# A change to a kernel

A Trainium2 kernel in raw Bass. Each change is traced through the code before it is run; then its result is given, and at the end why.

## The inputs

From the reference program:

~~~python
D_MODEL = 1024
BATCH = 1
SEQ = 1024
DEPTH = 1
DEC_BATCH = 8
DEC_SEQ = 16
PAST_LEN = 512
CHUNK = 64
N_META = 16
HEAD_DIM = 64
FOX_HEADS = 8
SWA_HEADS = 8
SWA_KV_HEADS = 2
WINDOW = 128
WINDOW_CHUNKS = WINDOW // CHUNK
SWA_BUF = min(WINDOW, PAST_LEN)
D_FF = 4 * D_MODEL
ROPE_THETA = 10000.0
Q_BLOCK = 128
EPS = 1e-6
FORGET_BIAS_INIT = 3.0
FOX_W = FOX_HEADS * HEAD_DIM
SWA_QW = SWA_HEADS * HEAD_DIM
SWA_KVW = SWA_KV_HEADS * HEAD_DIM
IN_SIZES = (FOX_W, FOX_W, FOX_W, FOX_HEADS, SWA_QW, SWA_KVW, SWA_KVW, D_MODEL, D_MODEL)
D_IN = sum(IN_SIZES)
kernel_name = "fox_swa_sink_meta_streaming_encoder_step"
_drawn_inputs = setup_inputs
def setup_inputs(seed: int = 0) -> dict:
    key = jax.random.key(seed)
    ks = jax.random.split(key, 20)
    nrm = lambda k, shape, scale: jax.random.normal(k, shape, jnp.float32) * scale
    return {
        'x_prompt': nrm(ks[0], (BATCH, SEQ, D_MODEL), 1.0),
        'x_sample': nrm(ks[1], (DEC_BATCH, DEC_SEQ, D_MODEL), 1.0),
        'cache_fox_k': nrm(ks[2], (DEPTH, DEC_BATCH, PAST_LEN, FOX_HEADS, HEAD_DIM), 1.0),
        'cache_fox_v': nrm(ks[3], (DEPTH, DEC_BATCH, PAST_LEN, FOX_HEADS, HEAD_DIM), 1.0),
        'cache_fox_logf': jax.nn.log_sigmoid(FORGET_BIAS_INIT + nrm(ks[4], (DEPTH, DEC_BATCH, PAST_LEN, FOX_HEADS), 1.0)),
        'cache_swa_k': nrm(ks[5], (DEPTH, DEC_BATCH, SWA_BUF, SWA_KV_HEADS, HEAD_DIM), 1.0),
        'cache_swa_v': nrm(ks[6], (DEPTH, DEC_BATCH, SWA_BUF, SWA_KV_HEADS, HEAD_DIM), 1.0),
        'meta_tokens': nrm(ks[7], (N_META, D_MODEL), 1.0),
        'w_in': nrm(ks[8], (DEPTH, D_MODEL, D_IN), D_MODEL ** -0.5),
        'b_forget': FORGET_BIAS_INIT + nrm(ks[9], (DEPTH, FOX_HEADS), 0.1),
        'attn_sinks': nrm(ks[10], (DEPTH, SWA_HEADS), 0.5),
        'w_o_fox': nrm(ks[11], (DEPTH, FOX_W, D_MODEL), FOX_W ** -0.5),
        'w_o_swa': nrm(ks[12], (DEPTH, SWA_QW, D_MODEL), SWA_QW ** -0.5),
        'w_out': nrm(ks[13], (DEPTH, D_MODEL, D_MODEL), D_MODEL ** -0.5),
        'g_pre_mix': 1.0 + nrm(ks[14], (DEPTH, D_MODEL), 0.05),
        'g_post_mix': 1.0 + nrm(ks[15], (DEPTH, D_MODEL), 0.05),
        'g_pre_mlp': 1.0 + nrm(ks[16], (DEPTH, D_MODEL), 0.05),
        'g_post_mlp': 1.0 + nrm(ks[17], (DEPTH, D_MODEL), 0.05),
        'w_up': nrm(ks[18], (DEPTH, D_MODEL, D_FF), D_MODEL ** -0.5),
        'w_down': nrm(ks[19], (DEPTH, D_FF, D_MODEL), D_FF ** -0.5),
    }
def setup_inputs(seed=0):
    import zlib
    import numpy as np
    out = dict(_drawn_inputs(seed))
    spreads = {}
    factors = {'attn_sinks': 8.0}
    for name, (base, spread) in spreads.items():
        noise = np.random.default_rng([zlib.crc32(name.encode()), seed]).standard_normal(out[name].shape)
        drawn = base * np.exp(spread * noise) if base else spread * noise
        out[name] = __import__('jax').numpy.asarray(drawn.astype(out[name].dtype))
    for name, factor in factors.items():
        out[name] = (out[name] * factor).astype(out[name].dtype)
    return out
~~~

## The kernel

This version passes the check below. Parts that the changes do not touch are left out, as marked.

~~~python
from contextlib import ExitStack
import concourse.bass as bass
from concourse import mybir
P = 128
F32 = mybir.dt.float32
F32R = mybir.dt.float32r
ALU = mybir.AluOpType
ACT = mybir.ActivationFunctionType
AX_X = mybir.AxisListType.X
D = 1024
KT = D // P
META, SEQ, STREAMS, NEW = 16, 1024, 8, 16
PAST, SBUF_WIN = 512, 128
SAMPLE = STREAMS * NEW
TOK = SEQ + SAMPLE
NT = META + TOK
KEYS = META + SEQ
S0 = KEYS
# ... lines 19 to 43 left out
SIDE = 16
# ... lines 45 to 52 left out
FOX_C = [6 + sum(len(fox_chunks(m % 8)) for m in range(n)) for n in range(SIDE + 1)]
FOX_R = [6 + sum(len(fox_rounds(m % 8)) for m in range(n)) for n in range(SIDE + 1)]
FC, FR = FOX_C[SIDE], FOX_R[SIDE]
# ... lines 56 to 61 left out
def layer(nc, I, O, scratch):
    o_scr, sig_scr, h_scr = scratch
    keep = ExitStack()
    with keep:
        def sb(name, shape, dt=F32, ctx=keep):
            return ctx.enter_context(nc.sbuf_tensor(name, shape, dt))
        def sem(name):
            return keep.enter_context(nc.semaphore(name))
# ... lines 70 to 84 left out
        small = sb("small", [P, 160])
        mx, nm, ssum, rinv = small[:, 0:12], small[:, 12:16], small[:, 16:24], small[:, 24:28]
        esink, sinkcur, bf = small[:, 28:32], small[:, 32:34], small[0:8, 34:35]
        sinkb, sinkrow = small[:, 36:44], small[:, 44:45]
        ssq, var, rv, rstd = small[:, 48:60], small[:, 60:72], small[:, 72:84], small[:, 84:96]
        nt1, nt2, ssq2 = small[:, 96:108], small[:, 108:120], small[:, 120:140]
        A = ExitStack()
        cst = sb("cst", [P, C_ALL], ctx=A)
        Xh = sb("Xh", [P, KT * NT], F32R, A)
        Xl = sb("Xl", [P, KT * NT], F32R, A)
        A1 = ExitStack()
        xt = [sb(f"xt{t}", [P, D], ctx=A1) for t in range(10)]
        gpre = sb("gpre", [P, D], ctx=A1)
        junk = sb("junk", [P, D], ctx=A1)
        A1.close()
        A2k = ExitStack()
        qTs = sb("qTs", [P, 4 * P], ctx=A2k)
        kTs = sb("kTs", [P, 4 * P], ctx=A2k)
        vTs = sb("vTs", [P, 4 * P], ctx=A2k)
        qbs = sb("qbs", [P, 4 * P], ctx=A2k)
        kbT = sb("kbT", [P, NT], ctx=A2k)
        vball = sb("vball", [P, 12 * P], ctx=A2k)
        vbs = sb("vbs", [P, P], ctx=A2k)
        lfq = sb("lfq", [8, NT], ctx=A2k)
# ... lines 109 to 122 stand in the diff
        selcur = sb("selcur", [8, 2 * P], ctx=A2)
# ... lines 124 to 144 stand in the diff
        A2k.close()
        A.close()
        Mk = ExitStack()
        Mh = sb("Mh", [P, KT * TOK], F32R, Mk)
        Ml = sb("Ml", [P, KT * TOK], F32R, Mk)
# ... lines 150 to 158 stand in the diff
        wol = sb("wol", [P, 8 * D], F32R, B2)
        gpost = sb("gpost", [P, D], ctx=B2)
        gmlp = sb("gmlp", [P, D], ctx=B2)
        xr = [sb(f"xr{s}", [P, D], ctx=B2) for s in range(2)]
        tb = [sb(f"tb{s}", [P, D], ctx=B2) for s in range(2)]
        jk = sb("jk", [P, D], ctx=B2)
        B2.close()
        B3 = ExitStack()
        Uh = sb("Uh", [P, GRP * TOK], F32R, B3)
        Ul = sb("Ul", [P, GRP * TOK], F32R, B3)
        yacc = sb("yacc", [P, TT * D], ctx=B3)
        dh = sb("dh", [P, GRP * D], F32R, B3)
        dl = sb("dl", [P, GRP * D], F32R, B3)
        B3.close()
        Mk.close()
        E1 = ExitStack()
        hend = sb("hend", [P, TT * D], ctx=E1)
        gend = sb("gend", [P, D], ctx=E1)
        jend = sb("jend", [P, D], ctx=E1)
        E1.close()
        Xh3 = Xh[:, :].rearrange("p (k n) -> p k n", k=KT)
        Xl3 = Xl[:, :].rearrange("p (k n) -> p k n", k=KT)
        Mh3 = Mh[:, :].rearrange("p (k n) -> p k n", k=KT)
        Ml3 = Ml[:, :].rearrange("p (k n) -> p k n", k=KT)
        Oh3 = Oh[:, :].rearrange("p (k n) -> p k n", k=KT)
        Ol3 = Ol[:, :].rearrange("p (k n) -> p k n", k=KT)
        raw_full = [sem(f"raw_full{s}") for s in range(2)]
        w_hi, w_lo = sem("w_hi"), sem("w_lo")
        gemm_done = sem("gemm_done")
        bank_free = [sem(f"bank_free{c}") for c in range(3)]
        tp_full = sem("tp_full")
        tp_free = [sem(f"tp_free{s}") for s in range(2)]
        sc_full, sc_free = sem("sc_full"), sem("sc_free")
        cst_in, cst_r = sem("cst_in"), sem("cst_r")
        x_in = [sem(f"x_in{t}") for t in range(10)]
        g_in, ssq_done, rstd_done, x_chain = sem("g_in"), sem("ssq_done"), sem("rstd_done"), sem("x_chain")
        sq_done, xs_done, x_hi, x_lo = sem("sq_done"), sem("xs_done"), sem("x_hi"), sem("x_lo")
        lf_chain, lf_act, lf_done, lf_out = sem("lf_chain"), sem("lf_act"), sem("lf_done"), sem("lf_out")
        zero_u, zero_s, y_zero, one_set = sem("zero_u"), sem("zero_s"), sem("y_zero"), sem("one_set")
        cur_copied, kv_out, tab_in = sem("cur_copied"), sem("kv_out"), sem("tab_in")
        nm_done, p_done, sum_inv, m_done = sem("nm_done"), sem("p_done"), sem("sum_inv"), sem("m_done")
        pv_done, o_done, o_out = sem("pv_done"), sem("o_done"), sem("o_out")
        es_done, tot_done = sem("es_done"), sem("tot_done")
        gate_1, sig_done, sig_out = sem("gate_1"), sem("sig_done"), sem("sig_out")
        rope_sh, rope_a, rope_b = sem("rope_sh"), sem("rope_a"), sem("rope_b")
        vb_done, kb_out = sem("vb_done"), sem("kb_out")
        swa_cur, q_moved, qk_moved = sem("swa_cur"), sem("q_moved"), sem("qk_moved")
# ... lines 206 to 212 stand in the diff
        g2_in, g3_in, rv_done = sem("g2_in"), sem("g3_in"), sem("rv_done")
        xr_in = [sem(f"xr_in{e}") for e in range(2)]
        dn_full, dn_free = sem("dn_full"), sem("dn_free")
        hT_full, hT_free, h_hi = sem("hT_full"), [sem(f"hT_free{e}") for e in range(2)], sem("h_hi")
        h_done, hn_done, sq_a, sq_b = sem("h_done"), sem("hn_done"), sem("sq_a"), sem("sq_b")
        h_out = [sem(f"h_out{e}") for e in range(2)]
        u_hi, u_sq, u_lo, d_hi, d_lo = sem("u_hi"), sem("u_sq"), sem("u_lo"), sem("d_hi"), sem("d_lo")
        yn_done, y_done, y_out = sem("yn_done"), [sem(f"y_done{e}") for e in range(2)], sem("y_out")
        def cols_of(w, c0, reg=None, step=0):
            v = w.rearrange("(k p) n -> p k n", p=P)
            cs_ = bass.ds(reg * step + c0, P) if step else slice(c0, c0 + P)
            return [(lambda d: d[:, 0:4, :], v[:, 0:4, cs_]), (lambda d: d[:, 4:8, :], v[:, 4:8, cs_])]
        def cols_qb(reg):
            v = I["w_in"].rearrange("(k p) n -> p k n", p=P)
            return [(lambda d, g=g: d[:, :, g * DH:(g + 1) * DH],
                     v[:, :, bass.ds(reg * DH + (COL_QB + g * 4 * DH), DH)]) for g in range(2)]
        def cols_gate(g0, reg=None, step=0):
            return cols_of(I["w_in"], COL_GA + g0 * P, reg, step * P)
        def load(sp, U, parts):
            if not isinstance(U.n, int) or U.n >= 2:
                sp.wait_ge(w_lo, U.n - 1)
            dst = raw[U.slot][:, :].rearrange("p (k n) -> p k n", k=KT)
            for part, src in parts:
# ... lines 236 to 261 left out
        def apart(eng):
            eng.wait_ge(cst_in, 32)
        def at(eng, x):
            return x if isinstance(x, int) else eng.snap(eng.to_reg(x))
        def gemm_wait(eng, U, c):
            eng.wait_ge(gemm_done, U.n * 3 + (c + 1))
# ... lines 268 to 273 left out
        def norm_sp(sp):
            sp.dma_start(ident[:, :], I["cst"][:, C_ID:C_ID + P]).then_inc(cst_in, 16)
            sp.dma_start(cst[:, :], I["cst"]).then_inc(cst_in, 16)
            for t in range(10):
                sp.dma_start(xt[t][0:XROWS[t], :], XSRC[t]).then_inc(x_in[t], 16)
# ... lines 279 to 288 left out
        def norm_act(act):
            act.wait_ge(x_chain, 1)
            for t in range(10):
                act.wait_ge(x_in[t], 16)
# ... lines 293 to 300 left out
            for t in range(10):
                n, c0 = XROWS[t], XCOL[t]
                for h in range(2):
                    act.wait_ge(tp_full, 2 * t + h + 1)
# ... lines 305 to 341 left out
        def norm_pe(pe):
            pe.wait_ge(cst_in, 32)
            for t in range(10):
# ... lines 345 to 351 left out
                for h in range(2):
# ... lines 353 to 357 left out
                    last.then_inc(tp_full, 1)
# ... lines 359 to 362 left out
        class Count:
            def __init__(self, b, per=0, it=0):
                self.slot = b % 2
                self.n = b + per * it if per else b
                self.half = b // 2 + (per // 2) * it if per else b // 2
        def later(base, d):
            return Count(base[0] + d, base[1], base[2])
        def positive(x):
            return not isinstance(x, int) or x > 0
        def round_fill(pe, R, blocks, n=P, m=P):
            if positive(R.half):
                pe.wait_ge(tp_free[R.slot], R.half)
            for j, src in enumerate(blocks):
                last = nc.tensor.transpose(four(tp[R.slot])[0:n, j, 0:m], src, ident[0:m, 0:m])
            last.then_inc(tp_full, 1)
        def round_read(eng, R):
            eng.wait_ge(tp_free[R.slot], R.half + 1)
        def rounds_read(eng, Rs):
            last = [(R.slot, at(eng, R.half + 1)) for R in list({R.slot: R for R in Rs}.values())]
            apart(eng)
            for slot, n in last:
                eng.wait_ge(tp_free[slot], n)
        def chunk_slot(pe, C):
            if positive(C.n) and not (isinstance(C.n, int) and C.n < 2):
                pe.wait_ge(sc_free, C.n - 1)
            return sc[C.slot]
        lz, le, lw_, ll, ld = (t[0:8, 0:NT] for t in (qcur, kcur, nB, nC, ktm))
# ... lines 390 to 393 left out
        def lf_dve(v):
# ... lines 395 to 410 left out
            nc.vector.memset(PT[0][0:8, 0:KEYS], 1.0).then_inc(lf_chain, 1)
            v.wait_ge(lf_chain, 8)
            nc.vector.tensor_tensor_scan(cum_lf[:, 0:KEYS], PT[0][0:8, 0:KEYS], lfq[:, 0:KEYS], 0.0,
# ... lines 414 to 419 left out
        def unit_read(eng, U):
            n = at(eng, U.n + 1)
            apart(eng)
            for c in range(3):
                eng.wait_ge(bank_free[c], n)
# ... lines 425 to 431 left out
        def kv_read(v, U, c, p, dst, first_round):
            if c == 0 and positive(p):
                v.wait_ge(cur_copied, p * 4)
                v.wait_ge(qk_moved, p * 2)
                v.wait_ge(tp_full, p * FR + (FOX_RB - FR + first_round + 3))
# ... lines 437 to 439 left out
        def gate_act(act, U, c, g):
            if c == 0 and positive(g):
                act.wait_ge(sig_out, g * 16)
# ... lines 443 to 451 left out
        def gate_store(sp, g):
            sp.wait_ge(sig_done, g * 3 + 3)
            dst = sig_scr[g * P:g * P + P, :] if isinstance(g, int) else sig_scr[bass.ds(g * P, P), :]
            sp.dma_start(dst, sig[:, :]).then_inc(sig_out, 16)
# ... lines 456 to 476 left out
        FOX_RB = NORM_R
        SWA_RB = FOX_RB + 4 * FR + 4
        SWA_CB = 4 * FC
        SAM_RB, SAM_CB = SWA_RB + 4 * SIDE, SWA_CB + 4 * SIDE
        class Fox:
            fox = True
            def __init__(self, p, it=None):
                self.p = p if it is None else it
                self.it = it
                self.N = self.p * SIDE
            def chunk(self, d):
                return Count(d, FC, self.it) if self.it is not None else Count(FC * self.p + d)
            def round(self, d):
                return Count(FOX_RB + d, FR, self.it) if self.it is not None else Count(FOX_RB + FR * self.p + d)
# ... lines 491 to 494 left out
            def blocks(self, n):
                h, i = divmod(n, 8)
                return [(k, P * j, vcur[0:k, P * j + DH * h:P * j + DH * h + DH])
                        for j, k in enumerate([P] * (i + 1) + [META])]
        class Swa:
            fox = False
            def __init__(self, r, it=None):
                self.p = r if it is None else it
                self.it = it
                self.N = self.p * SIDE + 4 * SIDE
            def chunk(self, d):
                return Count(SWA_CB + d, SIDE, self.it) if self.it is not None else Count(SWA_CB + SIDE * self.p + d)
            def round(self, d):
                return Count(SWA_RB + d, SIDE, self.it) if self.it is not None else Count(SWA_RB + SIDE * self.p + d)
# ... lines 509 to 519 left out
        def item_scores(pe, A_, n):
# ... lines 521 to 523 left out
            for C, a, b in A_.chunks(n):
                bank = chunk_slot(pe, C)
                if A_.fox:
                    diag = b == META + P * (i + 1)
                    last = nc.tensor.matmul(bank[:, 0:b - a], q_, kcur[hp, a:b], start=True, stop=not diag)
# ... lines 529 to 538 left out
        def item_max(v, A_, n):
            h, i = divmod(n, 8)
            ms, us, parts = 3 * (n % 4), u[n % 2], A_.chunks(n)
            full = [at(v, C.n + 1) for C, _, _ in parts]
# ... lines 543 to 546 left out
            v.wait_ge(tp_full, turned)
            if n == 0 and A_.fox:
                v.wait_ge(sc_free, ready)
            if n == 0 and not A_.fox:
                v.wait_ge(swa_cur, ready)
            for j, (C, a, b) in enumerate(parts):
# ... lines 553 to 555 left out
                bias = ckb[h][:, a:b] if A_.fox else cst[:, C_BAND0:C_BAND0 + b] if i == 0 else cst[:, C_BAND:C_BAND + b]
                init = -3e38 if A_.fox else sinkcur[:, h:h + 1]
                nc.vector.tensor_tensor_reduce(us[:, a:b], sc[C.slot][:, 0:b - a], bias, 1.0, init, ALU.subtract,
                                               ALU.max, mx[:, ms + j:ms + j + 1]).then_inc(sc_free, 1)
            v.wait_ge(sc_free, parts[-1][0].n + 1)
# ... lines 561 to 570 left out
        def item_inv(v, A_, n):
            s_ = slice(n % 4, n % 4 + 1)
            v.wait_ge(p_done, A_.N + (n + 1))
            if not A_.fox:
                t_ = slice(4 + n % 4, 5 + n % 4)
                v.wait_ge(es_done, A_.p * SIDE + (n + 1))
                nc.vector.tensor_tensor(ssum[:, t_], ssum[:, s_], esink[:, s_], ALU.add).then_inc(tot_done, 1)
                v.wait_ge(tot_done, A_.p * SIDE + (n + 1))
                s_ = t_
            nc.vector.reciprocal(rinv[:, n % 4:n % 4 + 1], ssum[:, s_]).then_inc(sum_inv, 1)
        def item_turn(pe, A_, n):
            pe.wait_ge(p_done, A_.N + (n + 1))
            bl = A_.blocks(n)
            for R, a, b in A_.rounds(n):
                round_fill(pe, R, [u[n % 2][:, c0:c0 + P] for _, c0, _ in bl[a:b]])
        def item_turned(act, A_, n):
            if positive(A_.N) or n >= 2:
                act.wait_ge(pv_done, A_.N + (n - 1))
            for R, a, b in A_.rounds(n):
                act.wait_ge(tp_full, R.n + 1)
                nc.scalar.activation(PT[n % 2][:, P * a:P * b], tp[R.slot][:, 0:P * (b - a)],
                                     ACT.Copy).then_inc(tp_free[R.slot], 1)
        def item_values(pe, A_, n):
            rounds_read(pe, [R for R, _, _ in A_.rounds(n)])
# ... lines 595 to 597 left out
            for j, (k, _, val) in enumerate(bl):
                last = nc.tensor.matmul(po[:, 0:DH], PT[n % 2][0:k, P * j:P * j + P], val,
                                        start=(j == 0), stop=(j == len(bl) - 1))
            last.then_inc(pv_done, 1)
        def item_out(v, A_, n):
            h, i = divmod(n, 8)
            v.wait_ge(pv_done, A_.N + (n + 1))
# ... lines 605 to 612 left out
        STEPS = SIDE + 3
# ... lines 614 to 616 left out
        def steps_pe(pe, A_, jobs):
            for s in range(STEPS):
                if 0 <= s - 2 < SIDE:
                    item_turn(pe, A_, s - 2)
                if s < SIDE:
# ... lines 622 to 624 left out
                if 0 <= s - 3 < SIDE:
                    item_values(pe, A_, s - 3)
        def steps_act(act, A_, jobs):
            for s in range(STEPS):
                if 0 <= s - 2 < SIDE:
                    item_turned(act, A_, s - 2)
                if s < SIDE:
# ... lines 632 to 634 left out
        def steps_dve(v, A_, jobs):
            for s in range(STEPS):
                if s < SIDE:
                    item_max(v, A_, s)
                if 0 <= s - 1 < SIDE:
                    item_inv(v, A_, s - 1)
                if 0 <= s - 3 < SIDE:
# ... lines 642 to 644 left out
        CKB = [(h, a, b) for h in range(2) for a, b in ((0, 400), (400, 912), (912, KEYS))]
# ... lines 646 to 675 left out
        def fox_turn_kv(pe, S, j):
# ... lines 677 to 679 left out
            round_fill(pe, S.A.round(j), [src[:, c0:c0 + P] for c0 in KVB[4 * (j % 3):4 * (j % 3) + 4]])
        def fox_setup_dve(v, S):
            A_ = S.A
            for U, src, dst in ((S.own[0], nA, qcur), (S.own[1], nB, kcur)):
                unit_read(v, U)
                nc.vector.tensor_copy(dst[:, :], src[:, :]).then_inc(qk_moved, 1)
            for m, (h, a, b) in enumerate(CKB):
                C = A_.chunk(m)
                v.wait_ge(sc_full, C.n + 1)
                nc.vector.tensor_copy(ckb[h][:, a:b], sc[C.slot][:, 0:b - a]).then_inc(sc_free, 1)
        def fox_setup_act(act, S):
            A_ = S.A
            if positive(A_.p):
                act.wait_ge(kv_out, A_.p * 96)
                act.wait_ge(pv_done, A_.N)
            act.wait_ge(lf_done, 1)
            for j in range(6):
                R = A_.round(j)
                dst = vcur if j < 3 else ktm
                w = P * len(KVB[4 * (j % 3):4 * (j % 3) + 4])
                act.wait_ge(tp_full, R.n + 1)
# ... lines 701 to 714 left out
        def fox_store_kv(sp, A_):
            for tm, first, p_out, s_out in ((vcur, 0, "fox_v_p", "fox_v_s"), (ktm, 3, "fox_k_p", "fox_k_s")):
                rounds_read(sp, [A_.round(first + j) for j in range(3)])
                full = part(O[p_out][0:SEQ, :], A_.p, P).rearrange("(j t) n -> t j n", t=P)
                sp.dma_start(full, tm[:, 0:SEQ].rearrange("t (j n) -> t j n", j=8)).then_inc(kv_out, 16)
                sp.dma_start(part(O[p_out][SEQ:KEYS, :], A_.p, P), tm[0:META, SEQ:SEQ + P]).then_inc(kv_out, 16)
                sp.dma_start(part(O[s_out], A_.p, P), tm[:, 9 * P:10 * P]).then_inc(kv_out, 16)
        opair3 = opair[:, :].rearrange("t (i n) -> t i n", i=8)
        def fox_store_o(sp, p):
            sp.wait_ge(o_done, p * SIDE + SIDE)
            sp.dma_start(part(o_scr, p, P).rearrange("(i t) n -> t i n", t=P), opair3).then_inc(o_out, 16)
        def swa_store_o(sp, r):
            sp.wait_ge(o_done, r * SIDE + 5 * SIDE)
            for g in range(2):
                sp.dma_start(part(o_scr, r, DH, FOX_W + g * 4 * DH).rearrange("(i t) n -> t i n", t=P),
# ... lines 730 to 751 left out
        def q_move(v, A_, r):
            ropes, scores = at(v, r * 3 + 5), at(v, A_.chunks(SIDE - 1)[-1][0].n + 1)
# ... lines 754 to 757 left out
        def fox_step_dve(v, S):
            fox_setup_dve(v, S)
            gate_dve(v, S.new[0], 0, S.p)
            def job(j, c):
                def run(e):
# ... lines 763 to 777 left out
                    else:
                        a, b = CHUNK_ALL[c]
                        e.wait_ge(kv_out, 4 * 96)
                        gemm_wait(e, S.new[2], c)
                        nc.vector.tensor_copy(ktm[:, a:b], gb[c][:, 0:b - a]).then_inc(bank_free[c], 1)
# ... lines 783 to 793 left out
        def fox_step_sp(sp, S, qb=None):
# ... lines 795 to 798 left out
            if S.last:
                sp.wait_ge(cur_copied, 4 * 4)
                sp.wait_ge(qk_moved, 4 * 2)
                sp.wait_ge(tp_full, S.A.round(6).n)
# ... lines 803 to 808 left out
        def swa_pre_pe(pe):
# ... lines 810 to 812 left out
            src = [ktm[:, c:c + P] for c in vcols] + [kbT[:, S0 - P:S0], kbT[:, S0:S0 + P]]
            for j in range(3):
                round_fill(pe, Count(SWA_RB - 4 + j), src[4 * j:4 * j + 4])
            R = Count(SWA_RB - 1)
# ... lines 817 to 819 left out
            last.then_inc(tp_full, 1)
        def swa_pre_act(act):
            for j in range(3):
                R = Count(SWA_RB - 4 + j)
                act.wait_ge(tp_full, R.n + 1)
                nc.scalar.activation(vball[:, 512 * j:512 * j + 512], tp[R.slot][:, :], ACT.Copy).then_inc(tp_free[R.slot], 1)
            R = Count(SWA_RB - 1)
            act.wait_ge(tp_full, R.n + 1)
            act.wait_ge(kv_out, 4 * 96)
            act.wait_ge(pv_done, 4 * SIDE)
            nc.scalar.activation(vcur[:, 0:80], tp[R.slot][:, 0:80], ACT.Copy).then_inc(tp_free[R.slot], 1)
        def swa_pre_pool(pool):
            unit_read(pool, Unit(U_PEEL + 2))
            nc.gpsimd.tensor_copy(vbs[:, :], ktm[:, S0:S0 + P]).then_inc(vb_done, 1)
        def swa_pre_sp(sp):
            for j in range(4):
                round_read(sp, Count(SWA_RB - 4 + j))
            for name, b in (("swa_v_p", 8), ("swa_v_s", 9), ("swa_k_p", 10), ("swa_k_s", 11)):
                sp.dma_start(O[name], vball[:, P * b:P * b + P]).then_inc(kb_out, 16)
            sp.dma_start(O["fox_f_p"][0:SEQ, :].rearrange("(j t) h -> t j h", t=P),
                         vcur[:, 0:64].rearrange("t (j h) -> t j h", j=8)).then_inc(kb_out, 16)
            sp.dma_start(O["fox_f_p"][SEQ:KEYS, :], vcur[0:META, 64:72]).then_inc(kb_out, 16)
            sp.dma_start(O["fox_f_s"], vcur[:, 72:80]).then_inc(kb_out, 16)
# ... lines 843 to 901 left out
        def swa_step_sp(sp, S, after=None):
# ... lines 903 to 907 left out
        SAM_ROUNDS = 10
# ... lines 909 to 913 left out
        clf4 = clf[:, :].rearrange("p (b t h) -> p b t h", b=STREAMS, t=4)
        osT3 = osT.rearrange("p (k n) -> p k n", k=8)
        class Sam:
            def __init__(self, it, e):
                self.b = it * 2 + e
                self.e, self.it = e, it
                self.U = Unit(U_SAM + e, 2, it)
                self.U = Unit(U_SAM + e, 2, it)
            def round(self, d):
                return Count(SAM_RB + SAM_ROUNDS * self.e + d, 2 * SAM_ROUNDS, self.it)
            def chunk(self, d):
                return Count(SAM_CB + 2 * self.e + d, 4, self.it)
# ... lines 926 to 928 left out
        def sam_caches(sp, S):
            e = S.e
            sp.wait_ge(sam_free, S.b + 1)
            for dst, src in ((kc, cfk), (vc, cfv)):
                sp.dma_start(dst[e][:, :].rearrange("p (t n) -> p t n", t=4),
                             src[bass.ds(S.b, 1), :, :, :].rearrange("o p t n -> p (o t) n")).then_inc(c_in[e], 16)
            for dst, src in ((kw, csk), (vw, csv)):
                sp.dma_start(dst[e][:, :], src[bass.ds(S.b, 1), :, :].rearrange("o p n -> p (o n)")
                             ).then_inc(c_in[e], 16)
            sp.dma_start(clf[:, 32 * e:32 * e + 32].rearrange("p (t h) -> p t h", t=4),
                         clg[bass.ds(S.b, 1), :, :, :].rearrange("o p t h -> p (o t) h")).then_inc(c_in[e], 16)
        def sam_sp(sp, it):
            for e in range(2):
                S = Sam(it, e)
                last = isinstance(it, int)
                load(sp, ahead(Unit(U_SAM + e, 2, it)), mix_parts(e) if last else cols_gate(10 + e, it, 2))
                if not (last and e):
                    sam_caches(sp, Sam(it, 1) if e == 0 else Sam(it + 1, 0))
                gate_store(sp, S.b + 8)
        def sam_pool(pool, it):
            for e in range(2):
                S = Sam(it, e)
# ... lines 951 to 957 left out
                qz3 = qz[:, :].rearrange("p (j n) -> p j n", j=4)
                qzs4 = qzs[:, :].rearrange("p (r g q) -> p r g q", r=4, g=2)
# ... lines 960 to 969 left out
        def sam_first_pe(pe, S):
            def turn_k(j):
                if j == 0:
                    pe.wait_ge(c_in[S.e], S.it * 80 + 80)
                round_fill(pe, S.round(j), [kc[S.e][:, 512 * t + P * j:512 * t + P * j + P] for t in range(4)])
            gemm(pe, S.U, 0, CHUNK_TOK[0], [lambda j=j: turn_k(j) for j in range(4)])
        def sam_rest_pe(pe, S, following):
                e, U = S.e, S.U
                def turn_f():
                    R = S.round(5)
                    pe.wait_ge(tp_free[R.slot], R.half)
                    for t in range(4):
                        last = nc.tensor.transpose(tp[R.slot][0:8, P * t:P * t + P], clf[:, 32 * e + 8 * t:32 * e + 8 * t + 8], ident[:, :])
                    last.then_inc(tp_full, 1)
                def turn_new(R, ks):
# ... lines 985 to 988 left out
                    last.then_inc(tp_full, 1)
                gemm(pe, U, 1, CHUNK_TOK[1], [lambda: round_fill(pe, S.round(4), [kw[e][:, :]]), turn_f,
# ... lines 991 to 996 left out
                for j in range(4):
                    last = nc.tensor.matmul(bank[:, :], qz[:, P * j:P * j + P], KcT[:, 512 * j:512 * j + 512],
# ... lines 999 to 1003 left out
                for j in range(4):
                    nc.tensor.matmul(bank[:, 0:NEW], qz[:, P * j:P * j + P], kvn[:, NEW * j:NEW * j + NEW],
                                     start=False, stop=(j == 3))
                for a, keys in ((32, kbT[:, 0:META]), (48, KwT[:, :]), (176, kvn[:, 8 * NEW:9 * NEW])):
                    last = nc.tensor.matmul(bank[:, a:a + keys.shape[1]], qzs[:, :], keys, start=True, stop=True)
# ... lines 1009 to 1011 left out
                round_fill(pe, S.round(8), [Ps[:, P * t:P * t + P] for t in range(4)])
                round_fill(pe, S.round(9), [Ps[:, 512:640], Pw[:, 0:P], Pw[:, META:META + P], Pw[:, META + P:META + 2 * P]])
# ... lines 1014 to 1016 left out
                pe.wait_ge(o_done, S.b * 6 + 8 * SIDE)
                for j in range(4):
                    for t in range(4):
                        nc.tensor.matmul(po[:, 32 * j:32 * j + 32], vc[e][:, 512 * t + P * j:512 * t + P * j + P],
# ... lines 1021 to 1024 left out
                nc.tensor.matmul(po[:, P:2 * P], vw[e][:, :], PTs[:, 6 * P:7 * P], start=False, stop=False)
                nc.tensor.matmul(po[:, P:2 * P], vn[:, 4 * P:5 * P], PTs[0:NEW, 7 * P:8 * P],
                                 start=False, stop=True).then_inc(sam_free, 1)
        mxs, nms, sms, tots, invs = (small[:, a:b] for a, b in ((140, 143), (143, 145), (145, 149), (149, 151), (151, 153)))
        def sam_first_act(act, S):
            for j in range(4):
                R = S.round(j)
                act.wait_ge(tp_full, R.n + 1)
                nc.scalar.activation(KcT[:, 512 * j:512 * j + 512], tp[R.slot][:, :], ACT.Copy).then_inc(tp_free[R.slot], 1)
            gate_act(act, S.U, 0, S.b + 8)
        def sam_rest_act(act, S, following):
            for j, dst, src in ((4, KwT[:, :], slice(0, P)), (6, vn[:, 0:512], slice(0, NEW))):
                R = S.round(j)
                act.wait_ge(tp_full, R.n + 1)
# ... lines 1039 to 1041 left out
            nc.scalar.activation(Ps[:, 0:512], sc[0][:, :], ACT.Exp, bias=nms[:, 0:1], accum_out=sms[:, 0:1]).then_inc(sc_free, 1)
            nc.scalar.activation(Ps[:, 512:528], sc[1][:, 0:NEW], ACT.Exp, bias=nms[:, 0:1], accum_out=sms[:, 1:2]).then_inc(s_exp, 1)
            nc.scalar.activation(Pw[:, 0:160], sc[1][:, 32:192], ACT.Exp, bias=nms[:, 1:2], accum_out=sms[:, 2:3]).then_inc(sc_free, 1)
            nc.scalar.activation(sms[:, 3:4], sinkrow, ACT.Exp, bias=nms[:, 1:2]).then_inc(s_exp, 1)
            gate_act(act, S.U, 2, S.b + 8)
            R = S.round(8)
            act.wait_ge(tp_full, R.n + 1)
# ... lines 1049 to 1052 left out
        def sam_rest_dve(v, S, following):
            R = S.round(5)
            v.wait_ge(tp_full, R.n + 1)
# ... lines 1056 to 1062 left out
            R = S.round(7)
            v.wait_ge(tp_full, R.n + 1)
# ... lines 1065 to 1073 left out
            v.wait_ge(sc_free, S.chunk(1).n + 1)
# ... lines 1075 to 1080 left out
            nc.vector.tensor_scalar(Ps[:, 0:528], Ps[:, 0:528], invs[:, 0:1], None, ALU.mult).then_inc(s_scl, 1)
            nc.vector.tensor_scalar(Pw[:, 0:160], Pw[:, 0:160], invs[:, 1:2], None, ALU.mult).then_inc(s_scl, 1)
            gate_dve(v, S.U, 1, S.b + 8)
            R = S.round(9)
            v.wait_ge(tp_full, R.n + 1)
# ... lines 1086 to 1089 left out
            v.wait_ge(sam_free, S.b + 3)
# ... lines 1091 to 1094 left out
                nc.vector.tensor_copy(osT3[hp, 0:4, bass.ds(S.b * NEW, NEW)], pf[hp, :, h, :]).then_inc(o_done, 1)
            for g in range(2):
                for s in range(2):
                    nc.vector.tensor_copy(osT3[DH * s:DH * s + DH, 4 + 2 * g:6 + 2 * g, bass.ds(S.b * NEW, NEW)],
                                          pw[DH * g:DH * g + DH, :, s, g, :]).then_inc(o_done, 1)
        def sam_dve_gate0(v, S):
            gate_dve(v, S.U, 0, S.b + 8)
        def streams(eng, first, rest):
            first(eng, Sam(0, 0))
            with eng.Fori(0, 3) as it:
                rest(eng, Sam(it, 0), Sam(it, 1))
                rest(eng, Sam(it, 1), Sam(it + 1, 0))
            rest(eng, Sam(3, 0), Sam(3, 1))
            rest(eng, Sam(3, 1), None)
        MIX_RB = SAM_RB + 8 * SAM_ROUNDS
        MIX_G = 3 * U_MIX
        OREADY = 8 * SIDE + 6 * STREAMS
        def mix_parts(f, reg=None):
            out = []
            for j, w in enumerate(("w_o_fox", "w_o_swa")):
                v = I[w].rearrange("(k p) n -> p k n", p=P)
                cs_ = slice(f * P, f * P + P) if reg is None else bass.ds(reg * (2 * P) + f * P, P)
                out.append((lambda d, j=j: d[:, 4 * j:4 * j + 4, :], v[:, :, cs_]))
            return out
# ... lines 1119 to 1136 stand in the diff
                nc.scalar.activation(H3[:, 4 * h:4 * h + 4, P * t:P * t + P], four(banks[h]), ACT.Copy).then_inc(sem_hi, 1)
        def split_dve(v, t, H3, L3, banks, sem_hi, free):
            for h in range(2):
                v.wait_ge(sem_hi, 2 * t + h + 1)
                nc.vector.tensor_tensor(L3[:, 4 * h:4 * h + 4, P * t:P * t + P], four(banks[h]),
                                        H3[:, 4 * h:4 * h + 4, P * t:P * t + P].bitcast(F32), ALU.subtract).then_inc(free[h], 1)
        class Mix:
            def __init__(self, it, s):
                self.s, self.f, self.it = s, it * 2 + s, it
                self.U = Unit(U_MIX + s, 2, it)
                self.g = it * 12 + (MIX_G + 6 * s)
                self.used = it * 4 + (U_MIX + 2 * s)
        def mix_pe(pe, M, y, c):
            if y == 0 and c == 0:
                pe.wait_ge(w_lo, M.U.n + 1)
                for h in range(2):
                    pe.wait_ge(tp_free[h], MIX_RB // 2 + 8)
                pe.wait_ge(o_lo, 1)
            pe.wait_ge(bank_free[c], M.used + y)
            a, b = 384 * c, 384 * c + 384
            for k in range(4):
                ws = slice((4 * y + k) * P, (4 * y + k + 1) * P)
                for j, (w_, x_) in enumerate(((wh, Oh3), (wl, Oh3), (wh, Ol3))):
                    last = nc.tensor.matmul(gb[c][:, 0:384], w_[M.U.slot][:, ws], x_[:, 4 * y + k, a:b],
# ... lines 1161 to 1227 left out
        def out_lo(eng, tt, k):
            U = Unit(U_OUT + k)
            eng.wait_ge(wo_hi, k + 1)
# ... lines 1231 to 1294 left out
        def stored(eng):
            eng.wait_ge(h_out[0], 16 * (TT // 2 + 1))
            eng.wait_ge(h_out[1], 16 * (TT // 2))
# ... lines 1298 to 1416 left out
        def end_sp(sp):
            sp.wait_ge(gemm_done, OUT_G + 12 * NGRP)
            stored(sp)
            sp.dma_start(gend[:, :], I["g_post_mlp"].to_broadcast([P, D])).then_inc(g3_in, 16)
            for t in range(TT):
                sp.dma_start(hend[:, D * t:D * t + D], h_scr[P * t:P * t + P, :]).then_inc(x_in[t], 16)
            for t in range(TT):
                sp.wait_ge(y_done[t % 2], t // 2 + 1)
                sp.dma_start(yrows[t], yacc[:, D * t:D * t + D]).then_inc(y_out, 16)
            sp.wait_ge(y_out, 16 * TT)
        def end_act(act):
            for t in range(TT):
                act.wait_ge(dn_free, DB + 18 * (NGRP - 1) + 2 * t + 2)
                if t:
                    act.wait_ge(sq_b, TT + t)
                nc.scalar.activation(jend[:, :], yacc[:, D * t:D * t + D], ACT.Square,
                                     accum_out=stat[:, 32 + t:33 + t]).then_inc(sq_b, 1)
            act.wait_ge(rv_done, 2 * TT + 1)
            nc.scalar.activation(stat[:, 62:71], stat[:, 52:61], ACT.Sqrt).then_inc(sq_done, 1)
        def end_dve(v):
            v.wait_ge(sq_b, 2 * TT)
            norm_var(v, stat[:, 32:41], stat[:, 42:51], stat[:, 52:61])
            v.wait_ge(sq_done, 2 * TT + 2)
            norm_newton(v, stat[:, 62:71], stat[:, 42:51], stat[:, 72:81])
            v.wait_ge(g3_in, 16)
            for t in range(TT):
                yt, ht = yacc[:, D * t:D * t + D], hend[:, D * t:D * t + D]
# ... lines 1444 to 1462 stand in the diff
            load(sp, Unit(2), cols_of(I["w_in"], COL_KA))
            load(sp, Unit(3), cols_of(I["w_in"], COL_VA))
            load(sp, Unit(4), cols_gate(0))
            load(sp, Unit(5), cols_of(I["w_in"], COL_QA + P))
            fox_step_sp(sp, FoxStep(0))
            fox_step_sp(sp, FoxStep(1))
            fox_step_sp(sp, FoxStep(2), cols_of(I["w_in"], COL_KB))
            fox_step_sp(sp, FoxStep(3), cols_qb(1))
# ... lines 1471 to 1489 stand in the diff
                    load(sp, ahead(M.U), mix_parts(2 + s, it))
                    sp.wait_ge(m_lo, M.f * 3 + 3)
                    sg_load(sp, s, 2 + s, it)
            out_sp(sp)
            with sp.Fori(0, NGRP) as g:
                mlp_sp(sp, g)
            end_sp(sp)
        @block.scalar
        def _(act):
            norm_act(act)
            hi(act, Unit(2))
            lf_act_(act)
            for c in range(3):
                q_read(act, Unit(1), c, 0)
            for n in (3, 4, 5):
                hi(act, Unit(n))
            fox_step_act(act, FoxStep(0))
            with act.Fori(1, 3) as it:
                fox_step_act(act, FoxStep(None, it))
            fox_step_act(act, FoxStep(3))
            swa_pre_act(act)
            with act.Fori(0, 3) as it:
                swa_step_act(act, SwaStep(None, it))
# ... lines 1513 to 1515 left out
            enter_mix(act)
            for t in range(8):
                split_act(act, t, Oh3, MIX_RB, tp, tp_full, o_hi, 0)
# ... lines 1519 to 1551 left out
        def _(v):
# ... lines 1553 to 1570 left out
            enter_mix(v)
# ... lines 1572 to 1591 left out
            v.wait_ge(y_zero, 1)
            v.sem_inc(u_lo, U_B)
            with v.Fori(0, NGRP) as g:
                for j in range(GRP):
                    for c in range(3):
                        mlp_up_dve(v, g, j, c)
                for t in range(TT):
                    for h in range(2):
                        mlp_down_dve(v, g, t, h)
            end_dve(v)
        @block.gpsimd
        def _(pool):
            for n in range(2):
                lo(pool, Unit(n))
            pool.wait_ge(tp_full, NORM_R)
            pool.wait_ge(tp_free[1], NORM_R // 2)
            for s in range(2):
                nc.gpsimd.memset(u[s][:, :], 0.0).then_inc(zero_u, 1)
            for n in range(2, 6):
                lo(pool, Unit(n))
            fox_step_pool(pool, FoxStep(0))
            with pool.Fori(1, 3) as it:
                fox_step_pool(pool, FoxStep(None, it))
            fox_step_pool(pool, FoxStep(3))
# ... lines 1616 to 1624 stand in the diff
                sam_pool(pool, it)
            def mix_step(M, more):
                for c in range(3):
                    mix_pool(pool, M, c)
                if more:
                    lo(pool, ahead(M.U))
            with pool.Fori(0, 3) as it:
                for s in range(2):
                    mix_step(Mix(it, s), True)
            for s in range(2):
                mix_step(Mix(3, s), False)
            for k in range(0, 8, 2):
                out_lo(pool, nc.gpsimd.tensor_tensor, k)
            for t in range(TT):
                out_pool(pool, t)
            pool.sem_inc(d_lo, 1)
            with pool.Fori(0, NGRP) as g:
                mlp_lo(pool, g, 0, 0)
                mlp_lo(pool, g, 1, 0)
                mlp_lo(pool, g, 0, 1)
                for j in range(GRP):
                    if j + 2 < GRP:
                        mlp_lo(pool, g, j + 2, 0)
                    if j + 1 < GRP:
                        mlp_lo(pool, g, j + 1, 1)
            end_pool(pool)
        @block.tensor
        def _(pe):
            norm_pe(pe)
            for n in (1, 2, 3):
                for c in range(3):
                    gemm(pe, Unit(n), c, CHUNK_ALL[c])
            pe.wait_ge(cst_r, 2)
            pe.wait_ge(zero_u, 2)
            fox_step_pe(pe, FoxStep(0))
            with pe.Fori(1, 3) as it:
# ... lines 1661 to 1670 stand in the diff
            with pe.Fori(0, 4) as it:
                for s in range(2):
                    mix_tile_pe(pe, Mix(it, s))
            out_pe(pe, (0, 1))
            for t in range(2, TT):
                out_pe(pe, (t,))
                out_turn(pe, t - 2)
            out_turn(pe, TT - 2)
            out_turn(pe, TT - 1)
            with pe.Fori(0, NGRP) as g:
                for j in range(GRP):
                    for c in range(3):
                        mlp_up_pe(pe, g, j, c)
                for t in range(TT):
                    for h in range(2):
                        mlp_down_pe(pe, g, t, h)
def tables():
    import numpy as np
    cst = np.zeros((P, C_ALL), np.float32)
    row = np.arange(P)
    cst[:, C_ID:C_ID + P] = np.eye(P, dtype=np.float32)
    cst[:, C_MASK:C_MASK + P] = np.where(row[None, :] <= row[:, None], 0.0, -BIG)
    band = np.zeros((P, META + 2 * P), np.float32)
    band[P // 2:, META:META + 64] = BIG
# ... lines 1695 to 1711 left out
_OUTS = [("y_prompt", (1, SEQ, D)), ("y_sample", (STREAMS, NEW, D)),
         ("fox_k_p", (1, 1, KEYS, HEADS, DH)), ("fox_v_p", (1, 1, KEYS, HEADS, DH)), ("fox_f_p", (1, 1, KEYS, HEADS)),
# ... lines 1714 to 1717 left out
def kernel(**inputs):
# ... lines 1719 to 1722 left out
    arrays, I = {}, {}
# ... lines 1724 to 1726 left out
        I[name] = nc.dram_tensor(f"in_{name}", a.shape, F32, kind="ExternalInput").ap()
    for name in ("w_in", "w_o_fox", "w_o_swa", "w_out", "w_up", "w_down"):
        I[name] = I[name].rearrange("o k n -> (o k) n")
# ... lines 1730 to 1734 left out
    scratch = [nc.dram_tensor(n, s, F32, kind="Internal").ap()
               for n, s in (("o_scr", (SEQ, D)), ("sig_scr", (2 * D, TOK)), ("h_scr", (TOK, D)))]
    layer(nc, I, O, scratch)
    r = run(nc, [arrays], core_ids=[0])
    return tuple(r.results[0][f"out_{name}"] for name, _ in _OUTS)
~~~

## The check

Each version is built for the chip and then run in the instruction-level simulator with its race detector on. The run must end, and the outputs must be finite and agree with the reference within bounds. A version can fail by a data race, a semaphore race, a deadlock, NaN or inf, wrong values, a read of memory that it has not written, or a refusal by the build. The simulator fills memory that was never written with NaN and refuses most reads of bytes that still belong to an earlier tile. The race detector takes semaphore waits and drains, with what follows from them, as order. Queue order serves between TensorE's matmuls and transposes, except in the row-tile case below; on another engine it does not order a compute instruction's write after an earlier compute instruction's read, whatever the distance. It also counts as data races, when nothing orders them, two engines on one PSUM bank and 32-partition quadrant, reads included; two matmuls from different row tiles of one tiling mode into one bank and quadrant; and two Pool instructions in which different Q7 cores both read or both write the same 16 partitions, the cores being counted from each operand's start partition. A wait on an engine's compute instruction covers its earlier compute instructions. Most reads of SBUF or PSUM bytes last written under another tensor's name are refused, padding included.

## Change 1, to the kernel above

~~~diff
--- before.py
+++ after.py
@@ -109,14 +109,14 @@
         cum_lf = sb("cum_lf", [8, KEYS], ctx=A2k)
         sig = sb("sig", [P, TOK], ctx=A2k)
         A2 = ExitStack()
+        ckb = [sb(f"ckb{h}", [P, KEYS], ctx=A2) for h in range(2)]
+        kcur = sb("kcur", [P, NT], ctx=A2)
+        vcur = sb("vcur", [P, 10 * P], ctx=A2)
+        ktm = sb("ktm", [P, 10 * P], ctx=A2)
         nA = sb("nA", [P, NT], ctx=A2)
         nB = sb("nB", [P, NT], ctx=A2)
         nC = sb("nC", [P, NT], ctx=A2)
         qcur = sb("qcur", [P, NT], ctx=A2)
-        kcur = sb("kcur", [P, NT], ctx=A2)
-        vcur = sb("vcur", [P, 10 * P], ctx=A2)
-        ktm = sb("ktm", [P, 10 * P], ctx=A2)
-        ckb = [sb(f"ckb{h}", [P, KEYS], ctx=A2) for h in range(2)]
         u = [sb(f"u{s}", [P, 9 * P], ctx=A2) for s in range(2)]
         PT = [sb(f"PT{s}", [P, 9 * P], ctx=A2) for s in range(2)]
         opair = sb("opair", [P, SEQ], ctx=A2)
@@ -124,21 +124,22 @@
         sh = osT_rl[:, 0:400]
         A2.close()
         A3 = ExitStack()
-        kc = [sb(f"kc{s}", [P, 4 * 512], ctx=A3) for s in range(2)]
-        vc = [sb(f"vc{s}", [P, 4 * 512], ctx=A3) for s in range(2)]
-        kw = [sb(f"kw{s}", [P, P], ctx=A3) for s in range(2)]
-        vw = [sb(f"vw{s}", [P, P], ctx=A3) for s in range(2)]
+        kc, vc, kw, vw = ([None, None] for _ in range(4))
+        for e in range(2):
+            kc[e], vc[e] = sb(f"kc{e}", [P, 4 * 512], ctx=A3), sb(f"vc{e}", [P, 4 * 512], ctx=A3)
+            kw[e], vw[e] = sb(f"kw{e}", [P, P], ctx=A3), sb(f"vw{e}", [P, P], ctx=A3)
+            if e == 0:
+                clf = sb("clf", [P, 2 * 32], ctx=A3)
+                qz = sb("qz", [P, 640], ctx=A3)
+                qzs = sb("qzs", [P, P], ctx=A3)
         KcT = sb("KcT", [P, 4 * 512], ctx=A3)
         KwT = sb("KwT", [P, P], ctx=A3)
-        qz = sb("qz", [P, 640], ctx=A3)
-        qzs = sb("qzs", [P, P], ctx=A3)
         kvn = sb("kvn", [P, 10 * NEW], ctx=A3)
         vn = sb("vn", [NEW, 5 * P], ctx=A3)
         Ps = sb("Ps", [P, 5 * P], ctx=A3)
         Pw = sb("Pw", [P, 272], ctx=A3)
         PTs = sb("PTs", [P, 8 * P], ctx=A3)
         one8 = sb("one8", [8, 512], ctx=A3)
-        clf = sb("clf", [P, 2 * 32], ctx=A3)
         lf16 = sb("lf16", [8, NEW], ctx=A3)
         cs = sb("cs", [8, 528], ctx=A3)
         A3.close()
@@ -150,9 +151,11 @@
         B1 = ExitStack()
         Oh = sb("Oh", [P, KT * TOK], F32R, B1)
         Ol = sb("Ol", [P, KT * TOK], F32R, B1)
-        ot = [sb(f"ot{s}", [P, D], ctx=B1) for s in range(2)]
         sga = [sb(f"sga{s}", [P, TOK], ctx=B1) for s in range(2)]
         sgb = [sb(f"sgb{s}", [P, TOK], ctx=B1) for s in range(2)]
+        ot = [None] + [sb(f"ot{s}", [P, D], ctx=B1) for s in (1, 2)]
+        sb("beyond_sample", [P, 800], ctx=B1)
+        ot[0] = sb("ot0", [P, D], ctx=B1)
         B1.close()
         B2 = ExitStack()
         woh = sb("woh", [P, 8 * D], F32R, B2)
@@ -206,7 +209,6 @@
         c_in = [sem(f"c_in{e}") for e in range(2)]
         sam_free, s_stage, s_cs, s_red = sem("sam_free"), sem("s_stage"), sem("s_cs"), sem("s_red")
         s_exp, s_sum, s_scl = sem("s_exp"), sem("s_sum"), sem("s_scl")
-        o_in = [sem(f"o_in{e}") for e in range(2)]
         sg_in = [sem(f"sg_in{e}") for e in range(2)]
         o_hi, o_lo, m_sum, m_hi, m_lo = sem("o_hi"), sem("o_lo"), sem("m_sum"), sem("m_hi"), sem("m_lo")
         wo_hi, wo_lo = sem("wo_hi"), [sem(f"wo_lo{e}") for e in range(2)]
@@ -1119,18 +1121,19 @@
         def enter_mix(eng):
             eng.wait_ge(gemm_done, MIX_G)
             eng.wait_ge(o_done, OREADY)
+            eng.wait_ge(sig_out, 16 * 16)
         def mix_load(sp, f):
-            if f >= 2:
-                sp.wait_ge(tp_full, MIX_RB + 2 * (f - 1))
-            sp.dma_start(ot[f % 2][:, :], o_scr[P * f:P * f + P, :]).then_inc(o_in[f % 2], 16)
+            if f >= 3:
+                sp.wait_ge(tp_full, MIX_RB + 2 * (f - 2))
+            sp.dma_start(ot[f % 3][:, :], o_scr[P * f:P * f + P, :]).then_inc(x_in[f], 16)
         def sg_load(sp, s, f, reg=None):
             for dst, base in ((sga, 0), (sgb, D)):
                 rows = slice(base + f * P, base + f * P + P) if reg is None else bass.ds(reg * (2 * P) + (base + f * P), P)
                 sp.dma_start(dst[s][:, :], sig_scr[rows, :]).then_inc(sg_in[s], 16)
         def split_o_pe(pe, t):
-            pe.wait_ge(o_in[t % 2], 16 * (t // 2 + 1))
+            pe.wait_ge(x_in[t], 32)
             for h in range(2):
-                round_fill(pe, Count(MIX_RB + 2 * t + h), [ot[t % 2][:, P * (4 * h + j):P * (4 * h + j) + P] for j in range(4)])
+                round_fill(pe, Count(MIX_RB + 2 * t + h), [ot[t % 3][:, P * (4 * h + j):P * (4 * h + j) + P] for j in range(4)])
         def split_act(act, t, H3, rb, banks, sem_full, sem_hi, n0):
             for h in range(2):
                 act.wait_ge(sem_full, rb + 2 * t + h + 1)
@@ -1444,19 +1447,26 @@
                 nc.vector.scalar_tensor_tensor(yt, yt, stat[:, 62 + t:63 + t], gend[:, :], ALU.mult, ALU.mult).then_inc(yn_done, 1)
                 if t % 2:
                     v.wait_ge(yn_done, t + 1)
-                    v.wait_ge(x_in[t], 32)
+                    v.wait_ge(x_in[t], 48 if t < 8 else 32)
                     nc.vector.tensor_tensor(yt, yt, ht, ALU.add).then_inc(y_done[1], 1)
         def end_pool(pool):
             for t in range(0, TT, 2):
                 yt, ht = yacc[:, D * t:D * t + D], hend[:, D * t:D * t + D]
                 pool.wait_ge(yn_done, t + 1)
-                pool.wait_ge(x_in[t], 32)
+                pool.wait_ge(x_in[t], 48 if t < 8 else 32)
                 nc.gpsimd.tensor_tensor(yt, yt, ht, ALU.add).then_inc(y_done[0], 1)
         block = keep.enter_context(nc.Block())
         def attention_done(eng):
             eng.wait_ge(kb_out, 16 * 7)
             eng.wait_ge(o_out, 16 * 12)
             eng.wait_ge(swa_cur, 8)
+        def fox_buffers_free(eng):
+            eng.wait_ge(kb_out, 16 * 7)
+            eng.wait_ge(kv_out, 16 * 24)
+            eng.wait_ge(vb_done, 1)
+            eng.wait_ge(tp_full, SWA_RB)
+            eng.wait_ge(pv_done, 4 * SIDE)
+            eng.wait_ge(sc_free, SWA_CB)
         @block.sync
         def _(sp):
             norm_sp(sp)
@@ -1471,19 +1481,20 @@
             swa_pre_sp(sp)
             swa_step_sp(sp, SwaStep(0))
             swa_step_sp(sp, SwaStep(1))
+            fox_buffers_free(sp)
+            sam_caches(sp, Sam(0, 0))
             swa_step_sp(sp, SwaStep(2), cols_gate(8))
             swa_step_sp(sp, SwaStep(3))
             attention_done(sp)
-            sam_caches(sp, Sam(0, 0))
+            mix_load(sp, 0)
             with sp.Fori(0, 3) as it:
                 sam_sp(sp, it)
             sam_sp(sp, 3)
-            sp.wait_ge(sig_out, 16 * 16)
             enter_mix(sp)
-            for f in range(8):
+            for f in range(1, 8):
                 mix_load(sp, f)
-                if f < 2:
-                    sg_load(sp, f, f)
+            sg_load(sp, 0, 0)
+            sg_load(sp, 1, 1)
             with sp.Fori(0, 3) as it:
                 for s in range(2):
                     M = Mix(it, s)
@@ -1616,9 +1627,12 @@
             swa_pre_pool(pool)
             with pool.Fori(0, 3) as it:
                 swa_step_pool(pool, SwaStep(None, it))
+            fox_buffers_free(pool)
+            for t_ in (qz, qzs):
+                nc.gpsimd.memset(t_[:, :], 0.0).then_inc(zero_s, 1)
             swa_step_pool(pool, SwaStep(3))
             attention_done(pool)
-            for t_ in (qz, qzs, Ps, Pw):
+            for t_ in (Ps, Pw):
                 nc.gpsimd.memset(t_[:, :], 0.0).then_inc(zero_s, 1)
             pool.wait_ge(zero_s, 4)
             with pool.Fori(0, 4) as it:
@@ -1661,10 +1675,10 @@
                 fox_step_pe(pe, FoxStep(None, it))
             fox_step_pe(pe, FoxStep(3))
             swa_pre_pe(pe)
+            pe.sem_inc(sam_free, 2)
             with pe.Fori(0, 3) as it:
                 swa_step_pe(pe, SwaStep(None, it))
             swa_step_pe(pe, SwaStep(3))
-            pe.sem_inc(sam_free, 2)
             streams(pe, sam_first_pe, sam_rest_pe)
             for t in range(8):
                 split_o_pe(pe, t)
~~~

### Trace

1. Hunks in order.
 - A2 order becomes `ckb`, `kcur`, `vcur`, `ktm`, then `nA`, `nB`, `nC`, `qcur`.
 - A3 groups `kc0, vc0, kw0, vw0, clf, qz, qzs` first, then the slot 1 caches, then `KcT` onwards.
 - B1 puts `sga`, `sgb` before `ot`, three `ot` slots, an 800-column filler and `ot0` last.
 - `o_in` is removed and `x_in[f]` reused; `enter_mix` gains `sig_out`; the end waits become 48 for t < 8.
 - `fox_buffers_free` is new. SP issues `sam_caches(Sam(0, 0))` after SWA step 1, and `mix_load(sp, 0)` before the samples.
 - Pool clears `qz`, `qzs` early. PE moves `sam_inc` of 2, that is `pe.sem_inc(sam_free, 2)`, ahead of the SWA steps.

2. A2 columns, in floats from its start: ckb0 0-1040, ckb1 -2080, kcur -3248, vcur -4528, ktm -5808, nA -6976, nB -8144, nC -9312, qcur -10480, u0 -11632, u1 -12784, PT0 -13936, PT1 -15088, opair -16112, selcur -16368. A3: kc0 0-2048, vc0 -4096, kw0 -4224, vw0 -4352, clf -4416, qz -5056, qzs -5184, slot 1 -9536, KcT -11584, KwT -11712, kvn -11872, vn -12512, Ps -13152, Pw -13424, PTs -14448, one8 -14960, lf16 -14976, cs -15504. The early bytes, 0-5184, lie only on ckb, kcur, vcur and ktm.

3. Are those four free at `fox_buffers_free`? ckb is read by the reduce that increments `sc_free`; SWA_CB = 4·FC counts every Fox chunk. kcur feeds the score matmuls, and each reduce reads their result, so the same count covers them. vcur is read by value matmuls (`pv_done` 64), by the K/V stores (`kv_out` 384 = 4·96) and by three of the seven `kb_out` stores. ktm is read by the stores, the `swa_pre_pe` turns (`tp_full` at SWA_RB) and the Pool copy (`vb_done`). ACT's last write of vcur precedes the `kb_out` stores through `round_read`. Printed accesses are covered. Lines 730-757 and 843-901, which could use these buffers in an SWA step, are left out.

4. Can the early call hang? `sam_caches` waits `sam_free` at 1, and the 2 is now posted before the SWA steps. The other waits are met by Fox and `swa_pre` work, all queued earlier. `c_in[0]` gets five DMAs, 80, matching `S.it * 80 + 80`. Sam(1,0) still needs `sam_free` 3, from the first sample's last matmul. Pool's `zero_s` totals 4 as before. No cycle appears.

5. Formerly `c_in[0]` carried `attention_done` to PE and onwards. Now it does not. KcT covers qcur and u0; ACT writes it after `tp_full` from PE, and PE is past every SWA score and turn by then. `item_turn` waited for `p_done`, so earlier DVE and ACT writes of u are included. KwT and vn on u1, and PTs on PT0 and PT1, follow later PE completions in the same way.

6. cs is different: 15088-15504 lies on opair, which the last SWA store reads by DMA. Does the DVE write wait for `o_out`? `sam_rest_dve` begins with `tp_full` of round 5, whose `turn_f` reads clf, loaded early, and waits for `tp_free`, that is for ACT's copy of round 3. The printed chain alone does not carry `o_out`. one8 must also be written before this stage, and DVE lines 1553-1570 and 1056-1062 are left out, so a wait there may close it. No failure can be claimed, but this is a real open point.

7. A1 against the new A2: A2k holds 8240 columns, so gpre and junk fall on A2 columns 2000-4048. kcur, used as `le` in the forget-gate work, now lies on them. That work follows a gemm on all of Xh and Xl, hence every transpose, scale and square. The norm reads are finished. ckb and vcur are written later still. u and PT keep their places.

8. `mix_load(sp, 0)` reads o_scr after `o_out` 192, which counts 4 Fox and 8 SWA stores. ot0 starts 44320 columns after the Mk base: 36864 + 4608 + 2048 + 800. A3 ends at C_ALL + 18688 + 8240 + 15504 = C_ALL + 42432, so the sample buffers are cleared if C_ALL is at most 1888. The filler's name fits that; C_ALL is left out. Any A2 tail there, selcur or opair, is finished at `attention_done`.

9. Slots: f = 1, 2 load after `enter_mix`. f = 3 reuses ot0 after `tp_full` MIX_RB + 2, which is split 0 complete; f = 7 reuses ot1 after MIX_RB + 10, which is split 4 complete. `x_in[t]` goes 16, 32, 48 for t < 8 and 16, 32 for t = 8, matching the waits. The stages are separated by long chains, so no wait can be met by another stage's increment.

10. With ot0 early, could ACT write Oh over sig before the last gate store? The new `eng.wait_ge(sig_out, 16 * 16)` stops that: 8 + 8 stores, all issued before SP's `enter_mix`. It also orders ACT after SP's `attention_done`, covering vball's stores. The gate loads now follow all eight o loads, which depend only on splits; splits need no gates.

11. B2 shifts partners: xr (36864-38912) previously lay on ot and now lies on sga0 and part of sga1. If `out_sp` loaded xr before the last mix multiply, that would race. The lines of `out_sp` are left out. tb lay partly on sga before, but it is written only after out matmuls, which need M finished.

12. Space: B1 ends at 45344 columns against 43520, and A2 ends at C_ALL + 43296. The kept total is not printed, so no sum can be formed. The memsets are plain SBUF writes by Pool, legal there, and qz and qzs are fully written under their own names before use.

13. Every printed hazard closes. The riskiest new access is the early cache DMA over ckb, kcur and vcur, closed by `eng.wait_ge(sc_free, SWA_CB)` and its companions. Two places rest on unseen waits, cs over opair and xr over sga; if either is open, a data race would be met first. The forecast is a pass, with moderate confidence.

Verdict before the run: it passes the check (chance of passing: 68 in 100).

### Result

The version passed the check.

## Why change 1 passed

A near version failed with a data race:

~~~text
RaceCondition: Single-core race (core 0)
WRITE(Ol) without proper synchronization with prior op READ(sig) that updates sig_out to 256, but this WRITE only waited on sig_out >= 240. The prior op is SDMA packets on HWDGE queue of SP (qSPDynamicHW) engines 0,1,2,3,4,5,6,7,8,9,10,11,12,13,14,15 (#198 on engine 0).
Prior Instruction I-403 :  SP DMACopy wait:S[sig_done]>=48 out=[dt.float32@sig_scr_set+2211840:[[1152, 128], [1, 1152]]] in=[dt.float32@sig_set:[[1152, 128], [1, 1152]]] queue=qSPDynamicHW mode=Copy oob_is_err=True cce_op=AluOpType.bypass single_packet=False ant_dge_precooked=True  update:S[sig_out]+=16
[cut]
~~~

From that version to this one:

~~~diff
--- before.py
+++ after.py
@@ -1122,4 +1122,5 @@
             eng.wait_ge(gemm_done, MIX_G)
             eng.wait_ge(o_done, OREADY)
+            eng.wait_ge(sig_out, 16 * 16)
         def mix_load(sp, f):
             if f >= 3:
@@ -1493,5 +1494,4 @@
             for f in range(1, 8):
                 mix_load(sp, f)
-            sp.wait_ge(sig_out, 16 * 16)
             sg_load(sp, 0, 0)
             sg_load(sp, 1, 1)
~~~

The easiest place to break was `sig` under the mix operands. By the printed sizes `sig` occupies columns C_ALL + 25776 to C_ALL + 26928, and `Ol` 27648 to 36864. C_ALL is not printed, but the message confirms that a write of `Ol` meets a read of `sig`.

In the kernel before the change SP waited for all 16 gate stores before any `mix_load`, so `o_in`, then PE's transposes, carried that order to ACT and DVE. The change issues `mix_load(sp, 0)` before the samples, so split 0 no longer brings it. `eng.wait_ge(sig_out, 16 * 16)` in `enter_mix`, which ACT, DVE and SP call, restores it.

The near version kept 256 only on SP, after the loads. Its blamed store waits `sig_done` 48, which is g·3 + 3 with g = 15, and raises `sig_out` to 256. The write of `Ol`, likely `split_dve`'s subtract, had only 240 behind it, likely through `gate_act`'s `g * 16` for g = 15. One store could still be reading `sig`.

The rule comes from the message: here the write of `Ol` must be ordered after the increment that ends the DMA's read of `sig`. The Trainium skill's DMA page agrees that only the completion semaphore's full count tells that a DMA is done.

On a chip. No chip run of this version is shown, and a pass in the simulator leaves that open.

The trace in hindsight. The forecast was right. Step 10 decided it: it asks about an overwrite of `sig` and quotes the closing line. It asks about `Oh`; the message names `Ol`.

Step 5, "KwT and vn on u1": KwT is 11584-11712 and u1 starts at 11632, so 48 columns lie on u0. Step 11, "tb lay partly on sga before": tb, 38912-40960, lay wholly within the former sga pair, 38912-41216.

Steps 3, 6 and 11 rested on left-out lines. The pass settles, for the checker, the SWA-step uses, `cs` over `opair` and `xr` over `sga`; none is reported. Steps 8 and 12 left C_ALL and the space total open; the build accepted the space, and no run reported a conflict at `ot0`.

To carry over. When a load is moved ahead of a wait that its completion used to carry to other engines, list every engine that relied on that chain and check that each one is still ordered after the old buffer's last DMA read, by its own wait or through a chain from an engine that waited.
